# A change to a kernel

A Trainium2 kernel in raw Bass. Each change is traced through the code before it is run; then its result is given, and at the end why.

## The inputs

From the reference program:

~~~python
D_MODEL = 1024
BATCH = 1
SEQ = 512
DEPTH = 2
DEC_BATCH = 8
DEC_SEQ = 4
PAST_LEN = 4096
PAGE_SIZE = 128
POOL_WIDTH = 256
POOL_WINDOWS = (2, 4, 8, 16)
POOL_GROUPS = 4
POOL_GROUP_DIM = POOL_WIDTH // POOL_GROUPS
POOL_HIST = max(POOL_WINDOWS) - 1
CONV_WIDTH = 256
CONV_K = 31
CONV_HIST = CONV_K - 1
N_HEADS = 8
QK_NOPE = 64
QK_ROPE = 32
V_HEAD = 64
Q_LORA = 192
KV_LORA = 128
ROPE_BASE = 10000.0
Q_BLOCK = 128
SCONV_WIDTH = 256
SCONV_K = 3
SCONV_HIST = SCONV_K - 1
N_BRANCH = 4
IN_COLS = POOL_WIDTH + 2 * CONV_WIDTH + Q_LORA + KV_LORA + QK_ROPE + 3 * SCONV_WIDTH + N_BRANCH * D_MODEL
N_GROUPS = 4
EXPERTS_PER_GROUP = 4
N_EXPERTS = N_GROUPS * EXPERTS_PER_GROUP
TOP_K = 2
D_FF_EXPERT = 256
ALPHA = (2 * DEPTH) ** 0.25
BETA = (8 * DEPTH) ** -0.25
LN_EPS = 1e-5
RMS_EPS = 1e-6
kernel_name = 'hybrid_pool_conv_mla_shortconv_hmoe_step'
~~~

The reference program's inputs, by name, type and shape:

~~~text
x_prompt: float32 [1, 512, 1024]
x_sample: float32 [8, 4, 1024]
cache_ckv: float32 [2, 320, 128, 128]
cache_krope: float32 [2, 320, 128, 32]
state_pool: float32 [2, 8, 15, 256]
state_conv: float32 [2, 8, 30, 256]
state_sconv: float32 [2, 8, 2, 256]
page_table: int32 [8, 32]
ln1_g: float32 [2, 1024]
ln1_b: float32 [2, 1024]
ln2_g: float32 [2, 1024]
ln2_b: float32 [2, 1024]
w_in: float32 [2, 1024, 5984]
pool_w: float32 [2, 4, 64, 64]
pool_scale: float32 [2, 256]
conv_w: float32 [2, 31, 256]
conv_b: float32 [2, 256]
conv_ln_g: float32 [2, 256]
conv_ln_b: float32 [2, 256]
q_norm_g: float32 [2, 192]
kv_norm_g: float32 [2, 128]
w_uq: float32 [2, 192, 768]
w_uk: float32 [2, 128, 8, 64]
w_uv: float32 [2, 128, 8, 64]
sconv_w: float32 [2, 3, 256]
p_pool: float32 [2, 256, 1024]
p_conv: float32 [2, 256, 1024]
p_attn: float32 [2, 512, 1024]
p_sconv: float32 [2, 256, 1024]
w_o: float32 [2, 1024, 1024]
router_g: float32 [2, 1024, 4]
router_g_b: float32 [2, 4]
router_e: float32 [2, 1024, 16]
router_e_b: float32 [2, 16]
exp_w_gate: float32 [2, 16, 1024, 256]
exp_w_up: float32 [2, 16, 1024, 256]
exp_w_down: float32 [2, 16, 256, 1024]
~~~

## The kernel

This version passes the check below. Parts that the changes do not touch are left out, as marked.

~~~python
from contextlib import ExitStack
import concourse.bass as bass
from concourse import mybir
ALU = mybir.AluOpType
ACT = mybir.ActivationFunctionType
AX = mybir.AxisListType
F32 = mybir.dt.float32
I32 = mybir.dt.int32
P = 128
D = 1024
KD = D // P
SEQ = 512
DB = 8
DS = 4
HP = SEQ // 2
HS = DB * DS // 2
HN = HP + HS
N = 2 * HN
DEPTH = 2
PAGE = 128
NPAGE = 32
POOLW, POOLH = 256, 15
CONVW, CONVK, CONVH = 256, 31, 30
NH, NOPE, ROPE, VH = 8, 64, 32, 64
QL, KVL = 192, 128
# ... lines 26 to 30 left out
SCALE = (NOPE + ROPE) ** -0.5
NEG = -1e30
# ... lines 33 to 37 left out
SLOTS = 7
TAPS = CONVK + SCK
SLOT = 2048
LOADS = NPAGE // 8
# ... lines 42 to 50 left out
def due(k, sem, n):
    return sem, k.base.get(sem.num, 0) + n
class Chain:
    def __init__(self, k, engine, sem):
        self.k, self.engine, self.sem, self.n = k, engine, sem, 0
    def step(self, ins):
        ins.then_inc(self.sem, 1)
        self.n += 1
    def settle(self, behind=0):
        if self.n > behind:
            self.engine.wait_ge(*due(self.k, self.sem, self.n - behind))
# ... lines 62 to 66 left out
def fill(k, sp, pos, tiles, width, src):
    before = [p for p in range(pos) if p not in POS_SKIP]
    last = [n for n, p in enumerate(before) if p % SLOTS == pos % SLOTS]
# ... lines 70 to 99 left out
        def _(sp):
            for i in range(4):
                sp.dma_start(k.xin[:, i, :], k.d["x_prompt"][0, i * P:(i + 1) * P, :]).then_inc(k.s_x[i], 16)
            for h in range(2):
                sp.dma_start(k.xins[0:HS, h, :],
                             k.d["x_sample"][4 * h:4 * h + 4].rearrange("b t d -> (b t) d")).then_inc(k.s_x[4], 16)
            first_inputs(k, sp, 0)
        @block.scalar
        def _(act):
            act.dma_start(k.ident[:], k.d["c_ident"]).then_inc(k.z_out, 16)
            first_rows(k, act, 0)
            for dst, src in ((k.rot, k.d["c_rot"]), (k.sel, k.d["c_sel"]), (k.cos, k.d["c_cos"]), (k.sin, k.d["c_sin"]),
                             (k.pcnt, k.d["c_pcnt"]), (k.cmask, k.d["c_cmask"]), (k.nmask, k.d["c_nmask"]),
                             (k.row, k.d["c_row"])):
                act.dma_start(dst[:], src).then_inc(k.s_const, 16)
            pt = k.d["page_table"].rearrange("b n -> (b n)")[None, :]
            act.dma_start(k.pages[:], pt.broadcast_to([P, DB * NPAGE])).then_inc(k.s_const, 16)
            act.wait_ge(*due(k, k.s_set, 9))
            act.dma_start(k.rotrep[NOPE:HEADK, :], k.d["c_rotrep"]).then_inc(k.s_const, 16)
# ... lines 119 to 145 left out
        def _(pe):
            pe.wait_ge(*due(k, k.z_out, 16))
            for u in range(8):
                pe.wait_ge(*due(k, k.s_x[u // 2], 16))
                for j in range(4):
                    f = 4 * (u % 2) + j
                    t = nc.tensor.transpose(k.ps[:, u, j * P:(j + 1) * P], k.xin[:, u // 2, f * P:(f + 1) * P], k.ident[:])
                t.then_inc(k.s_xt, 1)
            pe.wait_ge(*due(k, k.s_x[4], 32))
            for h in range(2):
                pe.wait_ge(*due(k, k.s_xc, h + 1))
                for f in range(KD):
                    t = nc.tensor.transpose(k.ps[:, h, f * HS:(f + 1) * HS], k.xins[0:HS, h, f * P:(f + 1) * P],
                                            k.ident[0:HS, 0:HS])
                t.then_inc(k.s_xt, 1)
        @block.vector
        def _(dve):
            for u in range(8):
                dve.wait_ge(*due(k, k.s_xt, u + 1))
                i, g = u // 2, u % 2
                nc.vector.tensor_copy(k.xT[:, 4 * g:4 * g + 4, i // 2, (i % 2) * P:(i % 2 + 1) * P],
                                      k.ps[:, u, :].rearrange("p (f n) -> p f n", f=4)).then_inc(k.s_xc, 1)
            for h in range(2):
                dve.wait_ge(*due(k, k.s_xt, 9 + h))
                nc.vector.tensor_copy(k.xT[:, :, h, HP:HN],
                                      k.ps[:, h, 0:KD * HS].rearrange("p (f n) -> p f n", f=KD)).then_inc(k.s_xc, 1)
def nc_block(nc):
    def run(body):
        with nc.Block() as block:
            body(block)
    return run
# ... lines 177 to 197 left out
    page, late, at = k.idxt[:, 0:DB * PAIRS], k.idxt[:, 16:17], k.idxt[:, 17:20]
# ... lines 199 to 225 left out
    for name, at, n in ROWS:
        queue.dma_start(k.prow[at:at + n, :], d[name][one].rearrange("a (c p) -> (a c) p", p=P)).then_inc(k.s_prm, 16)
    for at, lo, n, out in ((40, 0, P, 0), (41, P, QL - P, 0), (41, 0, 2 * P - QL, QL - P)):
# ... lines 229 to 240 left out
def project(k, l, n2):
    nc, d, ps = k.nc, k.d, k.ps
    @nc_block(nc)
    def _(block):
        @block.sync
        def _(sp):
# ... lines 247 to 265 left out
            sp.dma_start(d["new_pool_sample"][one, :, 0:POOLH - DS], d["state_pool"][one, :, DS:POOLH]).then_inc(k.s_kept, 16)
            sp.dma_start(d["new_conv_sample"][one, :, 0:CONVH - DS], d["state_conv"][one, :, DS:CONVH]).then_inc(k.s_kept, 16)
# ... lines 268 to 275 left out
        def _(act):
# ... lines 277 to 284 left out
            for u, (name, c, pos) in enumerate(A_UNITS):
# ... lines 286 to 295 left out
                elif name == "qa":
# ... lines 297 to 301 left out
                    last = nc.scalar.activation(k.qa[0:r, c], src[0:r], ACT.Identity, scale=k.prm[0:r, 40 + c:41 + c])
                    if c == 1:
                        last = nc.scalar.copy(k.qa[r:m, c], src[r:m])
# ... lines 305 to 319 left out
        def _(pool):
            if l:
                pool.wait_ge(*due(k, k.s_rows, 16 * 9))
            pool.memset(k.up_p[:, :, 0:POOLH], 0.0).then_inc(k.a_zero, 1)
            pool.memset(k.glu_p[:, :, 0:CONVH], 0.0).then_inc(k.a_zero, 1)
            pool.memset(k.v_p[:, :, 0:SCH], 0.0).then_inc(k.a_zero, 1)
            pool.wait_ge(*due(k, k.a_zero, 3))
            pool.memset(k.qa[QL - P + ROPE:P, 1], 0.0).then_inc(k.a_zero, 1)
            pool.wait_ge(*due(k, k.a_zero, 4))
            pool.memset(k.sqq[QL - P:P, 1], 0.0).then_inc(k.a_zero, 1)
            if l:
                for t in (k.wuqn, k.wuqr):
                    pool.memset(t[QL - P:P, 1], 0.0).then_inc(k.a_zero, 1)
                pool.wait_ge(*due(k, k.a_zero, 7))
                forget_experts(k, pool)
# ... lines 335 to 387 left out
        def _(dve):
# ... lines 389 to 398 left out
            for c in range(2):
                for src, sums, view, t in ((k.up_p[:, c], k.wp, prompt, POOLH + SEQ), (k.up_s[:, c], k.ws, sample, POOLH + DS)):
                    last, step, i = src, 1, 0
                    for _ in range((2, 4)[c]):
# ... lines 403 to 421 left out
                        last, step, i = out, 2 * step, i + 1
# ... lines 423 to 446 left out
            for tap in range(SCK):
                for c in range(2):
                    for src, dst in zip(windows(k.v_p, k.v_s, c, tap), (prompt(k.cv[:, c]), sample(k.cv[:, c]))):
                        if tap == 0:
                            ch.step(v.tensor_scalar(dst, src, k.sw[:, c, 0:1], None, ALU.mult))
                        else:
                            ch.settle(3)
                            ch.step(v.scalar_tensor_tensor(dst, src, k.sw[:, c, tap:tap + 1], dst, ALU.mult, ALU.add))
# ... lines 455 to 467 stand in the diff
    at = bass.IndirectOffsetOnAxis(ap=k.idxr[:, row:row + 1], axis=0)
    pool.indirect_dma_start(k.ckr[c], None, k.kr_table, at).then_inc(k.c_inr[c], 16)
B_UNITS = (["krr:D", "kro:D", "qss:A", "kss:A", "cmean:D", "wuk:A", "qn0:A", "qn1:A", "cvar:A", "qn2:A", "qn3:A", "qr0:D", "qr1:D",
            "rot0:D", "rot1:D", "ql:D", "mix0:A", "mix1:A", "qrep:A"] + [f"kn{i}:A" for i in range(4)]
           + ["vv0:D", "vv1:A", "ckvn:A", "krn:D", "qdr:D"])
B_AT = {name.split(":")[0]: n for n, name in enumerate(B_UNITS)}
HEADK = NOPE + ROPE
def b_taken(engine, upto):
    return sum(name.endswith(engine) for name in B_UNITS[:upto])
def attend(k, l):
# ... lines 478 to 483 stand in the diff
        return bank(name)[0:m, :, 0:HN]
    def width(i):
        return (i // 4 + 1) * P
    @nc_block(nc)
    def _(block):
        @block.sync
        def _(sp):
# ... lines 491 to 494 left out
            for b in range(DB):
                h, r = b // 4, DS * (b % 4)
                for s, (out, a, z) in enumerate(((d["new_pool_sample"], POOLH - DS, POOLH), (d["new_conv_sample"], CONVH - DS, CONVH))):
                    sp.dma_start(out[one, b, a:z].rearrange("a t c -> (a t) c"), k.stail[r:r + DS, s, h, :]).then_inc(k.s_out, 16)
                sp.dma_start(d["new_sconv_sample"][one, b].rearrange("a t c -> (a t) c"), k.stail[r + DS - SCH:r + DS, 2, h, :]).then_inc(k.s_out, 16)
            sp.wait_ge(*due(k, k.b_A, b_taken("A", B_AT["ckvn"] + 1)))
            sp.wait_ge(*due(k, k.b_D, b_taken("D", B_AT["krn"] + 1)))
            for dst, full, part, w in ((d["new_ckv_prompt"], k.ckvn, None, KVL), (d["new_krope_prompt"], k.krn, None, ROPE)):
                for i in range(4):
                    sp.dma_start(dst[one, 0, i * P:(i + 1) * P].rearrange("a t c -> (a t) c"), full[:, i, :]).then_inc(k.s_out, 16)
# ... lines 505 to 515 stand in the diff
            for b in range(4):
                pool.wait_ge(*due(k, k.c_inr[b], 16))
                pool.wait_ge(*due(k, k.c_in[b], 16))
            for g in range(2):
                keys = prompt(k.krp[NOPE:HEADK])[:, None].broadcast_to([ROPE, 4, 2, HP])
# ... lines 521 to 532 stand in the diff
            def take(name):
                act.wait_ge(*due(k, k.b_mm, B_AT[name] + 1))
# ... lines 535 to 560 left out
            for c in range(2):
                s.activation(k.bb[:, c], k.yc[:, c], ACT.Silu, scale=k.prm[:, 36 + c:37 + c], bias=k.prm[:, 38 + c:39 + c]).then_inc(k.b_sq, 1)
# ... lines 563 to 577 left out
            for i in range(TURNS + 2):
                j = i - 2
                if j >= 0:
                    if j >= 1:
                        act.wait_ge(*due(k, k.c_v, j))
                    for e in range(2):
                        act.wait_ge(*due(k, k.c_t, 2 * j + e + 1))
                        s.copy(k.probT[:, e, 0:width(j)], ps[:, T + e, 0:width(j)]).then_inc(k.c_pt, 1)
                if i < TURNS:
                    act.wait_ge(*due(k, k.c_m, i + 1))
                    if i >= 3:
                        act.wait_ge(*due(k, k.c_t, 2 * (i - 2)))
# ... lines 590 to 595 stand in the diff
            v = nc.vector
            def take(name):
                dve.wait_ge(*due(k, k.b_mm, B_AT[name] + 1))
# ... lines 599 to 615 left out
            v.tensor_copy(k.krnew[:], k.krp[:, :, HP:HN]).then_inc(k.b_kr, 1)
# ... lines 617 to 619 left out
            v.tensor_scalar(k.rqp[:], k.rq[:, 0:4], SCALE, None, ALU.mult).then_inc(k.b_qn, 1)
            v.tensor_scalar(k.nrq[:], k.rq[:, 0:4], -SCALE, None, ALU.mult).then_inc(k.b_qn, 1)
# ... lines 622 to 624 left out
            v.scalar_tensor_tensor(k.ckvT[:], k.kva[:, 0], k.prm[:, 42:43], k.rk[:], ALU.mult, ALU.mult).then_inc(k.b_ckv, 1)
# ... lines 626 to 665 left out
            def divide(i):
                dve.wait_ge(*due(k, k.c_exp, 2 * i + 2))
                ch.step(v.reciprocal(k.rs[:, i, :], k.sm[:, i, :]))
                ch.settle()
                for e in range(2):
                    p = k.prob[:, i % 3, e, 0:width(i)]
                    v.tensor_scalar(p, p, k.rs[:, i, e:e + 1], None, ALU.mult).then_inc(k.c_on, 1)
# ... lines 673 to 678 stand in the diff
                s = ps[:, S + 2 * (i % 2):S + 2 * (i % 2) + 2, :]
                ch.step(v.tensor_tensor(s[:, :, w - P:w], s[:, :, w - P:w], k.cmask[:, None, :].broadcast_to([P, 2, P]), ALU.add))
                ch.settle()
                ch.step(v.tensor_reduce(k.mx[:, i, :], s[:, :, 0:w], AX.X, ALU.max))
                ch.settle()
                v.tensor_scalar(k.nm[:, i, :], k.mx[:, i, :], k.nrq[:, i // 4:i // 4 + 1], None, ALU.mult).then_inc(k.c_m, 1)
                if i >= 1:
# ... lines 686 to 694 stand in the diff
            def buffer(name):
# ... lines 696 to 780 left out
            def scores(i):
                qb, pair = i // 4, i % 4
                if i >= 2:
                    pe.wait_ge(*due(k, k.c_exp, 2 * (i - 1)))
                for e in range(2):
                    t = m.matmul(ps[:, S + 2 * (i % 2) + e, 0:width(i)], columns(k.q96[0:HEADK, 2 * pair + e], qb // 2, qb % 2),
                                 k.k96[0:HEADK, 2 * pair + e, 0:width(i)], start=True, stop=True)
                t.then_inc(k.c_s, 1)
            def values(j):
                qb, pair = j // 4, j % 4
                pe.wait_ge(*due(k, k.c_pt, 2 * j + 2))
                if qb >= 2 and pair == 0:
                    pe.wait_ge(*due(k, k.c_cc, qb - 1))
                for b in range(qb + 1):
                    for e in range(2):
                        n = 2 * pair + e
                        t = m.matmul(ps[VH * e:VH * e + VH, O + qb % 2, pair * P:(pair + 1) * P], k.vh[:, b, n * VH:(n + 1) * VH],
                                     k.probT[:, e, b * P:(b + 1) * P], start=(b == 0), stop=(b == qb), skip_group_check=True)
                t.then_inc(k.c_v, 1)
            def turn(j):
                for e in range(2):
                    pe.wait_ge(*due(k, k.c_on, 2 * j + e + 1))
                    if j >= 1:
                        pe.wait_ge(*due(k, k.c_pt, 2 * j - 1 + e))
# ... lines 805 to 856 stand in the diff
                                         start=(c == 0), stop=(c == BLOCKS), skip_group_check=True)
                t.then_inc(k.d_s, 1)
            def turn_probs(s, g):
                pe.wait_ge(*due(k, k.d_exp, s + 1))
# ... lines 861 to 887 stand in the diff
            pe.wait_ge(*due(k, k.d_pnc, 1))
            for h in range(2):
# ... lines 890 to 989 stand in the diff
    d, tiles = k.d, BRANCH_TILES[b]
    pos = POS_BRANCH + 2 * (NB * mp + b)
    p = (d["p_pool"], d["p_conv"], d["p_attn"], d["p_sconv"])[b]
    fill(k, sp, pos, tiles, 256, rows(p, l, tiles)[:, :, 256 * mp:256 * mp + 256])
    c = C_GATE + b * D + 256 * mp
    fill(k, sp, pos + 1, KD, 256, rows(d["w_in"], l, KD)[:, :, c:c + 256])
def merge(k, l):
    nc, d, ps = k.nc, k.d, k.ps
# ... lines 998 to 1009 left out
    def sums(n):
        used = BRANCH_TILES[units[n][1]] * 256
        free = [k.ring[:, place(n) % SLOTS, used + i * H * P:used + (i + 1) * H * P] for i in range((SLOT - used) // (H * P))]
        s1, s2, s4 = (free + [k.spare])[0:3]
        return [t.rearrange("p (k n) -> p k n", k=H) for t in (s1, s2, s4)]
    @nc_block(nc)
# ... lines 1016 to 1021 stand in the diff
                fill(k, sp, POS_WO + i, 2, D, rows(d["w_o"], l, KD)[:, 2 * i:2 * i + 2, :])
# ... lines 1023 to 1088 left out
        def _(pool):
            forget_caches(k, pool)
        @block.scalar
        def _(act):
            s = nc.scalar
            act.wait_ge(*due(k, k.e_cm, 1))
            s.copy(k.cc[:, :, :, HP:HN], ps[:, 7, 0:P].rearrange("p (i h n) -> p i h n", i=4, h=2)).then_inc(k.e_c, 1)
            for n in range(len(units)):
# ... lines 1097 to 1100 left out
                s.copy(p1, A).then_inc(k.e_k, 1)
# ... lines 1102 to 1104 left out
                s.copy(u2, A).then_inc(k.e_k, 1)
# ... lines 1106 to 1108 left out
                s.copy(u3, A).then_inc(k.e_k, 1)
# ... lines 1110 to 1198 left out
def norm_root(act, nc, k, s, i, r):
    act.wait_ge(*due(k, s.mv, i + 1))
    nc.scalar.activation(k.rn[0:r, i, 0:1], k.mv[0:r, i, 1:2], ACT.Sqrt, bias=k.eps[0:r, 0:1]).then_inc(s.sd, 1)
def norm_apply(act, nc, k, s, i, r, out=None):
    x = k.x1[0:r, i, :]
    act.wait_ge(*due(k, s.rs, i + 1))
    nc.scalar.activation(x if out is None else out, x, ACT.Identity, scale=k.rn[0:r, i, 0:1], bias=k.rn[0:r, i, 1:2]).then_inc(s.z, 1)
def experts(k, l, n1, n2):
    nc, d, ps = k.nc, k.d, k.ps
# ... lines 1208 to 1210 left out
    last = l == DEPTH - 1
# ... lines 1212 to 1216 left out
        at = set_of(g) * WSET
# ... lines 1218 to 1225 left out
    def _(block):
# ... lines 1227 to 1357 left out
        def _(pe):
# ... lines 1359 to 1422 left out
            def turn(t):
                pe.wait_ge(*due(k, k.g_in[t % 2], 16 * (t // 2 + 1)))
                if t >= 1:
                    pe.wait_ge(*due(k, k.m_xtc, t))
                x = k.xg[:, t % 2, :].rearrange("t (p k) -> t k p", k=KD)
                for f in range(KD):
                    i = m.transpose(ps[:, 4 + f // 4, (f % 4) * P:(f % 4 + 1) * P], x[:, f, :], k.ident[:])
                i.then_inc(k.m_xt, 1)
# ... lines 1431 to 1435 left out
            def gate_up(t):
# ... lines 1437 to 1443 left out
                for f in range(KD):
                    for r, g in parts(ORDER[t]):
                        i = m.matmul(ps[r, 6 + t % 2, :], k.xgT[:, t % 2, f, r], gate_up_of(g)[:, f], start=(f == 0), stop=(f == KD - 1),
                                     skip_group_check=True)
# ... lines 1448 to 1455 left out
            def down(t):
# ... lines 1457 to 1462 left out
                for j in range(2):
                    for half in range(2):
                        for r, g in parts(ORDER[t]):
                            i = m.matmul(ps[r, half, :], k.hT[:, t % 2, j, r], down_of(g)[:, j, 512 * half:512 * half + 512], start=(j == 0), stop=(j == 1),
                                         skip_group_check=True)
# ... lines 1468 to 1489 left out
        def _(act):
# ... lines 1491 to 1519 left out
            def keep_rows(t):
# ... lines 1521 to 1523 left out
                s.copy(k.xgT[:, t % 2].rearrange("p (b f) n -> p b (f n)", b=2), ps[:, 4:6, :]).then_inc(k.m_xtc, 1)
            def keep_out(t):
# ... lines 1526 to 1528 left out
                s.copy(k.out[:, t % 2, 0:512], ps[:, 0, :]).then_inc(k.m_yA, 1)
# ... lines 1530 to 1540 left out
            def turned(i, half=KD):
                c, r = TOKENS[i]
                act.wait_ge(*due(k, n2.t, i + 1))
                for f in range(half):
                    t = s.activation(flat[:, f, c:c + r], ps[:, 4 + 2 * (i % 2) + f // 4, (f % 4) * P:(f % 4) * P + r], ACT.Identity,
                                     scale=k.prm[:, f:f + 1], bias=k.prm[:, KD + f:KD + f + 1])
# ... lines 1547 to 1558 left out
        def _(dve):
            v = nc.vector
            ch = Chain(k, dve, k.m_chain)
            def step(ins):
                ch.step(ins)
                ch.settle()
# ... lines 1565 to 1567 left out
            v.tensor_reduce(k.brow[:], k.rb.rearrange("p f c -> p c f"), AX.X, ALU.add).then_inc(k.m_gr, 1)
# ... lines 1569 to 1716 left out
            if last:
                x = k.x1[0:TOKENS[4][1], 4, :]
                dve.wait_ge(*due(k, k.m_ln2, 16 * 4))
                dve.wait_ge(*due(k, n2.z, 5))
# ... lines 1721 to 1728 stand in the diff
    pool.dma_reset(range(first, first + len(k.pool_sems)))
    pool.sem_clear(range(first, first + len(k.pool_sems)))
def forget_experts(k, pool):
    first = k.pool_sems[0].num
    pool.dma_reset(range(first, first + len(k.pool_sems)))
    pool.sem_clear(range(first, first + len(k.pool_sems)))
class Tiles:
    pass
def build(nc, dram):
# ... lines 1738 to 1740 left out
    with ExitStack() as ctx:
        ctx.enter_context(nc.allow_non_contiguous_dma(reason="small parameters, features onto partitions"))
        def sb(name, shape, dt=F32):
# ... lines 1744 to 1750 stand in the diff
        k.ring = stream[:, 0:SLOTS * SLOT].rearrange("p (s n) -> p s n", s=SLOTS)
        k.ident, k.ones, k.rot = sb("ident", [P, P]), sb("ones", [P, P]), sb("rot", [P, P])
        k.rotrep, k.sel = sb("rotrep", [P, P]), sb("sel", [P, 4 * P])
        k.cos, k.sin, k.pcnt = sb("cos", [P, N]), sb("sin", [P, N]), sb("pcnt", [P, 2, 2, HN])
        k.cmask, k.nmask = sb("cmask", [P, P]), sb("nmask", [HS, DB, 32])
        k.row, k.pages, k.idx = sb("row", [P, 1 + 4 + 8]), sb("pages", [P, DB * NPAGE], I32), sb("idx", [P, DB * LOADS], I32)
# ... lines 1757 to 1771 left out
        at = 0
        def take(*shape):
            nonlocal at
            size = 1
            for x in shape:
                size *= x
            assert at + size <= ARENA, (at, shape)
            t = arena[:, at:at + size]
            at += size
            if len(shape) == 1:
                return t
            names = "abcd"[:len(shape)]
            return t.rearrange(f"p ({' '.join(names)}) -> p {' '.join(names)}", **dict(zip(names, shape)))
        k.xin, k.xins = take(4, D), take(2, D)
        at = 0
        k.pooled, k.y, k.dd = take(2, 2, HN), take(2, 2, HN), take(2, 2, HN)
        k.ckvT, k.ckvn, k.ckvs, k.krn, k.krs = take(2, HN), take(4, P), take(2, P), take(4, 32), take(2, 32)
# ... lines 1789 to 1791 left out
        at = shared
        k.lat = take(NH, 2, HS)
        at = shared + 4 * 2 * HN
        k.cc = take(4, 2, HN)
        queries = at
        at = shared + 4 * 2 * HN
        k.q96, k.k96 = take(NH, 2, HN), take(NH, 512)
        k.vh, k.qs, _, k.krnew = take(4, 512), take(DB, 32), take(2, P), take(2, HS)
        k.qrep = k.fifth[:, 0:5 * DB * 32].rearrange("p (c b n) -> p c b n", c=5, b=DB)
        work = at
        k.qa, k.kva, k.sqk, k.qr = take(2, 2, HN), take(1, 2, HN), take(2, HN), take(2, 2, HN)
        k.krp, k.qrs = take(2, HN), take(2, 2, HS)
        at = work + 3 * 2 * 512 + 2 * 512 + 4 * 32
        k.rqp, k.nrq, k.rq = take(4), take(4), take(36)
        at = queries + 4 * 2 * HN
        k.sqc, k.rk, k.rc = take(2, 2, HN), take(2, HN), take(2, HN)
        at = work - 2 * 2 * HN - DB * 32 - 2 * P - 2 * HS
        k.sqq = take(2, 2, HN)
        at = shared
# ... lines 1811 to 1817 left out
        k.kcat = take(3, 2, 2, HS)
        assert at <= work - 2 * 2 * HN - DB * 32 - 2 * P - 2 * HS
        at = early
        k.hpool, k.hconv, k.hsc, k.prow, k.crow = take(256), take(2, 256), take(256), take(P), take(256)
        at = work
# ... lines 1823 to 1839 stand in the diff
        k.part, k.spare, late = take(3, HN), take(4 * P), take(2, KD // 2, HN)
        at = queries
# ... lines 1842 to 1845 left out
        at = WSETS * WSET - STREAM
        k.lnp = take(2, D)
        assert at <= queries + 4 * 2 * HN
        at = queries + 4 * 2 * HN
        k.h, k.hT, k.sgf, k.out = take(2, FF), take(2, 2, P), take(2, FF), take(2, D)
        assert at <= queries + 4 * 2 * HN + KD * 2 * HN
        at = queries + 4 * 2 * HN
        k.cmp, k.here, k.into, k.sent = take(MORE, NE), take(2, 5, P), take(10, TILES), take(2, 5, 3, TILES)
        at = queries + 4 * 2 * HN + KD * 2 * HN
        k.x1 = take(5, D)
        at = queries + 4 * 2 * HN + 2 * FF + 2 * 2 * P + 2 * FF + 2 * D
# ... lines 1857 to 1860 left out
        k.b12, k.slotf, k.hot, k.which, k.off = take(2, 5), take(2, 5), take(2, 5, NE), take(MORE), take(NE)
# ... lines 1862 to 1871 left out
        k.valid, k.before = sb("valid", [P, 5]), sb("before", [P, P])
# ... lines 1873 to 1885 left out
        k.ckv_table = d["cache_ckv"].rearrange("l n (r j) c -> (l n r) (j c)", j=8)
        k.kr_table = d["cache_krope"].rearrange("l n (r j) c -> (l n r) (j c)", j=16)
        def sem(name):
            return ctx.enter_context(nc.semaphore(name))
        k.base, k.per_layer = {}, []
        def layer(name, count):
            k.per_layer.append((sem(name), count))
            return k.per_layer[-1][0]
        k.s_const, k.s_set, k.s_xt, k.s_xc, k.s_idx, k.s_rows, k.z_out = sem("s_const"), sem("s_set"), sem("s_xt"), sem("s_xc"), sem("s_idx"), sem("s_rows"), sem("z_out")
        k.s_x = [sem(f"s_x{i}") for i in range(5)]
# ... lines 1896 to 1901 left out
        k.c_s, k.c_t, k.c_v, k.c_m, k.c_exp = sem("c_s"), sem("c_t"), sem("c_v"), sem("c_m"), sem("c_exp")
        k.c_on, k.c_pt, k.c_ct, k.c_cc = sem("c_on"), sem("c_pt"), sem("c_ct"), sem("c_cc")
        k.d_sn, k.d_kr, k.d_kc, k.d_s, k.d_m, k.d_exp = layer("d_sn", 1), layer("d_kr", 32), layer("d_kc", 32), layer("d_s", 8), layer("d_m", 10), layer("d_exp", 8)
        k.d_fade, k.d_pt, k.d_ptc, k.d_pv, k.d_o = layer("d_fade", 8), layer("d_pt", 16), layer("d_ptc", 16), layer("d_pv", 16), layer("d_o", 9)
        k.d_pn, k.d_pnt, k.d_pnc, k.d_pvn, k.d_fin = layer("d_pn", 2), layer("d_pnt", 1), layer("d_pnc", 1), layer("d_pvn", 1), layer("d_fin", 2)
        k.d_ft, k.d_lat, k.d_chain = layer("d_ft", 2), layer("d_lat", 2), layer("d_chain", 31)
# ... lines 1908 to 1915 left out
        k.m_pos, k.m_slot, k.m_back, k.m_ids, k.m_ln2 = layer("m_pos", 1), layer("m_slot", 2), layer("m_back", 1), layer("m_ids", 1), sem("m_ln2")
# ... lines 1917 to 1921 left out
        k.w_dn = [layer(f"w_dn{i}", 16 * loads[i]) for i in range(WSETS)] + [k.s_x[1], k.s_xc]
# ... lines 1923 to 1930 stand in the diff
        k.o_in = [k.pool_sems[4 + 2 * i:6 + 2 * i] for i in range(WSETS + 2)]
        k.prompt_sems = [k.c_s, k.c_t, k.c_v, k.c_m, k.c_exp, k.c_on, k.c_pt, k.c_ct, k.c_cc]
# ... lines 1933 to 1935 left out
        n2.mv, n2.sd, n2.rs, n2.z, n2.x, n2.t, n2.c = k.prompt_sems[0:7]
        n2.p = k.prompt_sems[8]
        k.m_y4, k.m_y = k.prompt_sems[5], k.prompt_sems[7]
        k.m_td = k.prompt_sems[7]
# ... lines 1940 to 1943 left out
        k.base[k.w_gu[WSETS + 1].num], k.base[k.w_dn[WSETS + 1].num] = 16, 10
# ... lines 1945 to 1951 stand in the diff
                k.base[x.num] = k.base.get(x.num, 0) + n
# ... lines 1953 to 1956 left out
OUTS = [('y_prompt', (1, SEQ, D)), ('y_sample', (DB, DS, D)),
# ... lines 1958 to 1963 left out
def constants():
# ... lines 1965 to 1985 left out
    nmask = np.full((HS, DB, NH, DS), NEG, f)
# ... lines 1987 to 2012 left out
~~~

## The check

Each version is built for the chip and then run in the instruction-level simulator with its race detector on. The run must end, and the outputs must be finite and agree with the reference within bounds. A version can fail by a data race, a semaphore race, a deadlock, NaN or inf, wrong values, a read of memory that it has not written, or a refusal by the build. The simulator fills memory that was never written with NaN and refuses most reads of bytes that still belong to an earlier tile. The race detector takes semaphore waits and drains, with what follows from them, as order. Queue order serves between TensorE's matmuls and transposes, except in the row-tile case below; on another engine it does not order a compute instruction's write after an earlier compute instruction's read, whatever the distance. It also counts as data races, when nothing orders them, two engines on one PSUM bank and 32-partition quadrant, reads included; two matmuls from different row tiles of one tiling mode into one bank and quadrant; and two Pool instructions in which different Q7 cores both read or both write the same 16 partitions, the cores being counted from each operand's start partition. A wait on an engine's compute instruction covers its earlier compute instructions. Most reads of SBUF or PSUM bytes last written under another tensor's name are refused, padding included.

## Change 1, to the kernel above

~~~diff
--- before.py
+++ after.py
@@ -455,13 +455,15 @@
             ch.settle()
             v.tensor_tensor(k.dd[:], k.dd[:], k.cv[:], ALU.mult).then_inc(k.a_done, 1)
 STEPS = 8
-UNITS = 2 * STEPS
-BUFS = 3
-def load_keys(k, pool, s, b):
-    c = (s % BUFS) * 4 + b
+UNITS = 4 * STEPS
+KEEP = 15
+AHEAD = 12
+TURNED = 6
+def load_keys(k, pool, u):
+    s, b = u // 4, u % 4
     row = (4 * (s // LOADS) + b) * LOADS + s % LOADS
     at = bass.IndirectOffsetOnAxis(ap=k.idx[:, row:row + 1], axis=0)
-    pool.indirect_dma_start(k.ckv[:, s % BUFS, b, :], None, k.ckv_table, at).then_inc(k.c_in[c], 16)
+    pool.indirect_dma_start(k.ckv[u % KEEP], None, k.ckv_table, at).then_inc(k.c_in[u % KEEP], 16)
 def load_rotary(k, pool, p, b):
     c = (p % 2) * 4 + b
     row = (4 * (p // PAIRS) + b) * PAIRS + p % PAIRS
@@ -478,6 +480,12 @@
     nc, d, ps = k.nc, k.d, k.ps
     TURNS = 4 * 4
     S, T, O = 0, 4, 6
+    V, MISC = 6, 7
+    BLOCKS = KVL // 32
+    KEYS = 8 * 32
+    fresh = ps[:, S, KEYS:2 * KEYS]
+    def quadrant(b):
+        return slice(32 * b, 32 * b + 32)
     def bank(name):
         return ps[:, 2 * (B_AT[name] % 4):2 * (B_AT[name] % 4) + 2, :]
     def both(name, m=P):
@@ -505,11 +513,13 @@
             for dst, part in ((d["new_ckv_sample"], k.ckvs), (d["new_krope_sample"], k.krs)):
                 for h in range(2):
                     sp.dma_start(dst[one, 4 * h:4 * h + 4].rearrange("a b t c -> (a b t) c"), part[0:HS, h, :]).then_inc(k.s_out, 16)
+            sp.wait_ge(*due(k, k.d_pv, 2 * (STEPS - 2) + 2))
+            fill_branch(k, l, sp, 0, 0)
         @block.gpsimd
         def _(pool):
             for b in range(4):
                 load_rotary(k, pool, 0, b)
-                load_keys(k, pool, 0, b)
+                load_keys(k, pool, b)
             pool.wait_ge(*due(k, k.b_kr, 1))
             pool.wait_ge(*due(k, k.b_ckv, 1))
             pool.wait_ge(*due(k, k.b_z, 1))
@@ -521,12 +531,24 @@
                 nc.gpsimd.tensor_copy(k.k96[NOPE:HEADK, 4 * g:4 * g + 4].rearrange("p n (h t) -> p n h t", h=2), keys).then_inc(k.b_kk, 1)
             pool.wait_ge(*due(k, k.b_kk, 2))
             pool.wait_ge(*due(k, k.b_mm, B_AT["kn3"] + 1))
-            for s in range(1, BUFS):
-                for b in range(4):
-                    if s == 2:
-                        load_rotary(k, pool, 1, b)
-                    load_keys(k, pool, s, b)
-                    pool.wait_ge(*due(k, k.c_in[s * 4 + b], 16))
+            for u in range(4, AHEAD):
+                if u >= 8:
+                    load_rotary(k, pool, 1, u - 8)
+                load_keys(k, pool, u)
+                pool.wait_ge(*due(k, k.c_in[u], 16))
+            pool.wait_ge(*due(k, k.c_t, 2 * TURNS))
+            load_keys(k, pool, KEEP - 1)
+            pool.wait_ge(*due(k, k.c_v, TURNS))
+            for u in range(AHEAD, KEEP - 1):
+                load_keys(k, pool, u)
+            for u in range(KEEP, UNITS):
+                if u in (KEEP, KEEP + 8):
+                    pair = 2 + (u - KEEP) // 8
+                    pool.wait_ge(*due(k, k.d_kr, 8 * (pair - 1)))
+                    for b in range(4):
+                        load_rotary(k, pool, pair, b)
+                pool.wait_ge(*due(k, k.d_pv, 2 * ((u - KEEP) // 4) + 2))
+                load_keys(k, pool, u)
         @block.scalar
         def _(act):
             s = nc.scalar
@@ -590,6 +612,25 @@
                     for e in range(2):
                         s.activation(k.prob[:, i % 3, e, 0:width(i)], ps[:, S + 2 * (i % 2) + e, 0:width(i)], ACT.Exp, bias=k.nm[:, i, e:e + 1],
                                      scale=k.rqp[:, i // 4:i // 4 + 1], accum_out=k.sm[:, i, e:e + 1]).then_inc(k.c_exp, 1)
+            act.wait_ge(*due(k, k.d_m, 2))
+            for h in range(2):
+                s.activation(k.pn[:, h, :], k.sn[:, h, :], ACT.Exp, bias=k.nmx[:, h, 0:1], scale=SCALE, accum_out=k.sums[:, h, 0:1]).then_inc(k.d_pn, 1)
+            act.wait_ge(*due(k, k.c_t, 2 * TURNS))
+            for u in range(STEPS):
+                h, i = u // LOADS, u % LOADS
+                act.wait_ge(*due(k, k.d_m, u + 3))
+                if u >= 1:
+                    act.wait_ge(*due(k, k.d_pt, 2 * u))
+                s.activation(k.prob2.rearrange("p (j i n) -> p i j n", j=8, n=32), ps[:, 0:4, 0:KEYS].rearrange("p i (j n) -> p i j n", n=32),
+                             ACT.Exp, bias=k.nmx[:, h, i + 1:i + 2], scale=SCALE, accum_out=k.sums[:, h, i + 1:i + 2]).then_inc(k.d_exp, 1)
+                s.activation(k.fade[:, h, i:i + 1], k.mxs[:, h, i:i + 1], ACT.Exp, bias=k.nmx[:, h, i + 1:i + 2], scale=SCALE).then_inc(k.d_fade, 1)
+                for g in range(2):
+                    act.wait_ge(*due(k, k.d_pt, 2 * u + g + 1))
+                    if u == 0:
+                        act.wait_ge(*due(k, k.c_v, TURNS))
+                    else:
+                        act.wait_ge(*due(k, k.d_pv, 2 * u + g - 1))
+                    s.copy(k.pT[:, g].rearrange("p j n -> p (j n)"), ps[:, T + g, :]).then_inc(k.d_ptc, 1)
         @block.vector
         def _(dve):
             ch = Chain(k, dve, k.b_chD)
@@ -673,6 +714,34 @@
             def block_keep(qb):
                 dve.wait_ge(*due(k, k.c_v, 4 * qb + 4))
                 v.tensor_copy(columns4(k.cc, qb), ps[:, O + qb % 2, :].rearrange("p (i n) -> p i n", i=4)).then_inc(k.c_cc, 1)
+            ch2 = Chain(k, dve, k.d_chain)
+            def turn_rotary(s, b):
+                c = (s // 2 % 2) * 4 + b
+                if s >= 2:
+                    dve.wait_ge(*due(k, k.d_s, s - 1))
+                dve.wait_ge(*due(k, k.c_inr[c], 16 * (s // 4 + 1)))
+                v.transpose(k.krT[s % 2][:, b, :], k.ckr[c][:, KEYS * (s % 2):KEYS * (s % 2) + KEYS]).then_inc(k.d_kr, 1)
+            def turn_keys(u):
+                if u >= TURNED:
+                    dve.wait_ge(*due(k, k.d_s, (u - TURNED) // 4 + 1))
+                dve.wait_ge(*due(k, k.c_in[u % KEEP], 16 * (u // KEEP + 1)))
+                v.transpose(k.kT[:, u % TURNED, :], k.ckv[u % KEEP]).then_inc(k.d_kc, 1)
+            def gather_values(u):
+                h, i = u // LOADS, u % LOADS
+                dve.wait_ge(*due(k, k.d_fade, u + 1))
+                dve.wait_ge(*due(k, k.d_pv, 2 * u + 2))
+                dve.wait_ge(*due(k, k.d_o, u + 1))
+                v.scalar_tensor_tensor(k.outs[:, h, :], k.outs[:, h, :], k.fade[:, h, i:i + 1], ps[:, V, 0:P], ALU.mult, ALU.add).then_inc(k.d_o, 1)
+                if i == LOADS - 1:
+                    ch2.settle()
+                    ch2.step(v.reciprocal(k.sums[:, h, 0:1], k.sums[:, h, 0:1]))
+                    ch2.settle()
+                    dve.wait_ge(*due(k, k.d_o, u + 2))
+                    v.tensor_scalar(k.outs[:, h, :], k.outs[:, h, :], k.sums[:, h, 0:1], None, ALU.mult).then_inc(k.d_fin, 1)
+            def finish(h):
+                dve.wait_ge(*due(k, k.d_ft, h + 1))
+                v.tensor_copy(k.lat[:, :, h, :].rearrange("p n (b t) -> p b n t", t=DS),
+                              ps[:, MISC, 0:P].rearrange("p (b n t) -> p b n t", b=4, n=NH)).then_inc(k.d_lat, 1)
             for i in range(TURNS):
                 w = width(i)
                 dve.wait_ge(*due(k, k.c_s, i + 1))
@@ -686,9 +755,60 @@
                     divide(i - 1)
                 if i % 4 == 3 and i >= 7:
                     block_keep(i // 4 - 1)
+                if 4 <= i < 8:
+                    turn_rotary(0, i - 4)
             divide(TURNS - 1)
-            block_keep(2)
+            turn_keys(0)
+            turn_keys(1)
+            dve.wait_ge(*due(k, k.d_sn, 1))
+            ch2.step(v.tensor_copy(k.maskT[:], fresh[:, 32:32 + HS]))
+            ch2.settle()
+            for h in range(2):
+                ch2.step(v.tensor_tensor(k.sn[:, h, :], fresh[:, h * HS:(h + 1) * HS], k.maskT[:], ALU.add))
+            ch2.settle()
+            for h in range(2):
+                ch2.step(v.reduce_max(k.mxs[:, h, 0:1], k.sn[:, h, :], AX.X))
+            ch2.settle()
+            for h in range(2):
+                v.tensor_scalar(k.nmx[:, h, 0:1], k.mxs[:, h, 0:1], -SCALE, None, ALU.mult).then_inc(k.d_m, 1)
+            turn_keys(2)
+            turn_keys(3)
             block_keep(3)
+            dve.wait_ge(*due(k, k.c_t, 2 * TURNS))
+            for b in range(4):
+                turn_rotary(1, b)
+            turn_keys(4)
+            dve.wait_ge(*due(k, k.d_pnt, 1))
+            v.tensor_copy(k.pnT[0:HS].rearrange("p h n -> p (h n)"), ps[0:HS, MISC, 2 * P:4 * P]).then_inc(k.d_pnc, 1)
+            turn_keys(5)
+            for u in range(STEPS):
+                h, i = u // LOADS, u % LOADS
+                dve.wait_ge(*due(k, k.d_s, u + 1))
+                ch2.step(v.tensor_reduce(k.top[:, u:u + 1], ps[:, 0:4, 0:KEYS], AX.XY, ALU.max))
+                ch2.settle()
+                ch2.step(v.tensor_tensor(k.mxs[:, h, i + 1:i + 2], k.mxs[:, h, i:i + 1], k.top[:, u:u + 1], ALU.max))
+                ch2.settle()
+                v.tensor_scalar(k.nmx[:, h, i + 1:i + 2], k.mxs[:, h, i + 1:i + 2], -SCALE, None, ALU.mult).then_inc(k.d_m, 1)
+                if u == 0:
+                    dve.wait_ge(*due(k, k.d_pvn, 1))
+                    v.tensor_copy(k.outs[:].rearrange("p h n -> p (h n)"), ps[:, V, 0:2 * P]).then_inc(k.d_o, 1)
+                if u + 1 < STEPS:
+                    turn_keys(4 * u + 6)
+                    turn_keys(4 * u + 7)
+                if u >= 1:
+                    gather_values(u - 1)
+                dve.wait_ge(*due(k, k.d_fade, u + 1))
+                ch2.settle()
+                ch2.step(v.scalar_tensor_tensor(k.sums[:, h, 0:1], k.sums[:, h, 0:1], k.fade[:, h, i:i + 1], k.sums[:, h, i + 1:i + 2], ALU.mult, ALU.add))
+                if u + 2 < STEPS:
+                    for b in range(4):
+                        turn_rotary(u + 2, b)
+                    turn_keys(4 * u + 8)
+                    turn_keys(4 * u + 9)
+                if u == LOADS + 1:
+                    finish(0)
+            gather_values(STEPS - 1)
+            finish(1)
         @block.tensor
         def _(pe):
             m = nc.tensor
@@ -805,52 +925,29 @@
                     for b in range(j // 4 + 1):
                         t = m.transpose(ps[:, T + e, b * P:(b + 1) * P], k.prob[:, j % 3, e, b * P:(b + 1) * P], k.ident[:])
                     t.then_inc(k.c_t, 1)
-            for i in range(TURNS + 3):
-                if i < TURNS:
-                    scores(i)
-                if 0 <= i - 3:
-                    values(i - 3)
-                if 0 <= i - 2 < TURNS:
-                    turn(i - 2)
-def attend_sample(k, l):
-    nc, ps = k.nc, k.ps
-    PT, V, MISC = 4, 6, 7
-    BLOCKS = KVL // 32
-    KEYS = 8 * 32
-    def quadrant(b):
-        return slice(32 * b, 32 * b + 32)
-    @nc_block(nc)
-    def _(block):
-        @block.sync
-        def _(sp):
-            for x in k.prompt_sems:
-                sp.sem_clear(x)
-            sp.wait_ge(*due(k, k.d_pv, 2 * (STEPS - BUFS) + 2))
-            fill_branch(k, l, sp, 0, 0)
-        @block.gpsimd
-        def _(pool):
-            for s in range(BUFS, STEPS):
-                pool.wait_ge(*due(k, k.d_pv, 2 * (s - BUFS) + 2))
-                for b in range(4):
-                    load_keys(k, pool, s, b)
-                if s % 2 == 1 and s + 1 < STEPS:
-                    pool.wait_ge(*due(k, k.d_kr, 4 * (s - 1)))
+            def new_scores():
+                pe.wait_ge(*due(k, k.c_exp, 2 * TURNS - 2))
+                m.transpose(fresh[:, 32:32 + HS], k.nmask[0:HS, 0:4].rearrange("p b q -> p (b q)"), k.ident[0:HS, 0:HS])
+                for h in range(2):
                     for b in range(4):
-                        load_rotary(k, pool, (s + 1) // 2, b)
-        @block.tensor
-        def _(pe):
-            m = nc.tensor
-            def scores(s):
+                        out = fresh[quadrant(b), h * HS:(h + 1) * HS]
+                        m.matmul(out, k.qs[:, 4 * h + b, :], k.ckvT[:, h, HP:HN], start=True, stop=False, skip_group_check=True)
+                        t = m.matmul(out, k.qrep[0:32, BLOCKS, 4 * h + b, :], k.krnew[0:32, h, :], start=False, stop=True, skip_group_check=True)
+                t.then_inc(k.d_sn, 1)
+            def cache_scores(s):
                 h = s // LOADS
                 pe.wait_ge(*due(k, k.d_kr, 4 * s + 4))
                 pe.wait_ge(*due(k, k.d_kc, 4 * s + 4))
                 if s >= 1:
                     pe.wait_ge(*due(k, k.d_exp, s))
+                else:
+                    pe.wait_ge(*due(k, k.d_m, 2))
+                    pe.wait_ge(*due(k, k.c_exp, 2 * TURNS))
                 for c in range(BLOCKS + 1):
                     for i in range(4):
                         for b in range(4):
                             if c < BLOCKS:
-                                keys = k.kT[quadrant(i), s % 2, b, :].rearrange("p (j c n) -> p c j n", j=8, n=32)[:, c]
+                                keys = k.kT[quadrant(i), (4 * s + b) % TURNED, :].rearrange("p (j c n) -> p c j n", j=8, n=32)[:, c]
                             else:
                                 keys = k.krT[s % 2][quadrant(i), b, :]
                             t = m.matmul(ps[quadrant(b), i, 0:KEYS], k.qrep[quadrant(i), c, 4 * h + b, :], keys,
@@ -861,27 +958,31 @@
                 if s >= 1:
                     pe.wait_ge(*due(k, k.d_ptc, 2 * s + g - 1))
                 for j in range(4):
-                    t = m.transpose(ps[:, PT + g, j * P:(j + 1) * P], k.prob2[:, s % 2, (4 * g + j) * P:(4 * g + j + 1) * P], k.ident[:])
+                    t = m.transpose(ps[:, T + g, j * P:(j + 1) * P], k.prob2[:, (4 * g + j) * P:(4 * g + j + 1) * P], k.ident[:])
                 t.then_inc(k.d_pt, 1)
-            def values(s, g):
+            def cache_values(s, g):
                 pe.wait_ge(*due(k, k.d_ptc, 2 * s + g + 1))
                 pe.wait_ge(*due(k, k.d_o, s + 1))
                 for j in range(4):
                     for b in range(4):
-                        t = m.matmul(ps[quadrant(b), V, 0:P], k.pT[:, g, j, quadrant(b)], k.ckv[:, s % BUFS, b, (4 * g + j) * P:(4 * g + j + 1) * P],
+                        t = m.matmul(ps[quadrant(b), V, 0:P], k.pT[:, g, j, quadrant(b)], k.ckv[(4 * s + b) % KEEP][:, (4 * g + j) * P:(4 * g + j + 1) * P],
                                      start=(g == 0 and j == 0), stop=(g == 1 and j == 3), skip_group_check=True)
                 t.then_inc(k.d_pv, 1)
             def finish(h):
                 pe.wait_ge(*due(k, k.d_fin, h + 1))
                 m.transpose(ps[:, MISC, 0:P], k.outs[:, h, :], k.ident[:]).then_inc(k.d_ft, 1)
-            m.transpose(ps[:, MISC, 32:32 + HS], k.nmask[0:HS, 0:4].rearrange("p b q -> p (b q)"), k.ident[0:HS, 0:HS])
-            for h in range(2):
-                for b in range(4):
-                    out = ps[quadrant(b), MISC, h * HS:(h + 1) * HS]
-                    m.matmul(out, k.qs[:, 4 * h + b, :], k.ckvT[:, h, HP:HN], start=True, stop=False, skip_group_check=True)
-                    t = m.matmul(out, k.qrep[0:32, BLOCKS, 4 * h + b, :], k.krnew[0:32, h, :], start=False, stop=True, skip_group_check=True)
-            t.then_inc(k.d_sn, 1)
+            for i in range(TURNS + 3):
+                if i < TURNS:
+                    scores(i)
+                if 0 <= i - 3:
+                    values(i - 3)
+                if 0 <= i - 2 < TURNS:
+                    turn(i - 2)
+                if i == TURNS:
+                    new_scores()
+            cache_scores(0)
             pe.wait_ge(*due(k, k.d_pn, 2))
+            pe.wait_ge(*due(k, k.c_cc, 4))
             for h in range(2):
                 t = m.transpose(ps[0:HS, MISC, 2 * P + h * P:2 * P + (h + 1) * P], k.pn[:, h, :], k.ident[:])
             t.then_inc(k.d_pnt, 1)
@@ -890,100 +991,15 @@
                 for b in range(4):
                     t = m.matmul(ps[quadrant(b), V, h * P:(h + 1) * P], k.pnT[0:HS, h, quadrant(b)], k.ckvs[0:HS, h, :], start=True, stop=True, skip_group_check=True)
             t.then_inc(k.d_pvn, 1)
-            scores(0)
             for s in range(STEPS):
                 if s + 1 < STEPS:
-                    scores(s + 1)
+                    cache_scores(s + 1)
                 for g in range(2):
                     turn_probs(s, g)
                 for g in range(2):
-                    values(s, g)
+                    cache_values(s, g)
                 if s == LOADS:
                     finish(0)
-            finish(1)
-        @block.scalar
-        def _(act):
-            s = nc.scalar
-            act.wait_ge(*due(k, k.d_m, 2))
-            for h in range(2):
-                s.activation(k.pn[:, h, :], k.sn[:, h, :], ACT.Exp, bias=k.nmx[:, h, 0:1], scale=SCALE, accum_out=k.sums[:, h, 0:1]).then_inc(k.d_pn, 1)
-            for u in range(STEPS):
-                h, i = u // LOADS, u % LOADS
-                act.wait_ge(*due(k, k.d_m, u + 3))
-                if u >= 2:
-                    act.wait_ge(*due(k, k.d_pt, 2 * u - 2))
-                s.activation(k.prob2[:, u % 2, :].rearrange("p (j i n) -> p i j n", j=8, n=32), ps[:, 0:4, 0:KEYS].rearrange("p i (j n) -> p i j n", n=32),
-                             ACT.Exp, bias=k.nmx[:, h, i + 1:i + 2], scale=SCALE, accum_out=k.sums[:, h, i + 1:i + 2]).then_inc(k.d_exp, 1)
-                s.activation(k.fade[:, h, i:i + 1], k.mxs[:, h, i:i + 1], ACT.Exp, bias=k.nmx[:, h, i + 1:i + 2], scale=SCALE).then_inc(k.d_fade, 1)
-                for g in range(2):
-                    act.wait_ge(*due(k, k.d_pt, 2 * u + g + 1))
-                    if u >= 1:
-                        act.wait_ge(*due(k, k.d_pv, 2 * u + g - 1))
-                    s.copy(k.pT[:, g].rearrange("p j n -> p (j n)"), ps[:, PT + g, :]).then_inc(k.d_ptc, 1)
-        @block.vector
-        def _(dve):
-            ch = Chain(k, dve, k.d_chain)
-            v = nc.vector
-            def turn(s):
-                if s >= 2:
-                    dve.wait_ge(*due(k, k.d_s, s - 1))
-                for b in range(4):
-                    c = (s // 2 % 2) * 4 + b
-                    dve.wait_ge(*due(k, k.c_inr[c], 16 * (s // 4 + 1)))
-                    v.transpose(k.krT[s % 2][:, b, :], k.ckr[c][:, KEYS * (s % 2):KEYS * (s % 2) + KEYS]).then_inc(k.d_kr, 1)
-                    dve.wait_ge(*due(k, k.c_in[(s % BUFS) * 4 + b], 16 * (s // BUFS + 1)))
-                    v.transpose(k.kT[:, s % 2, b, :], k.ckv[:, s % BUFS, b, :]).then_inc(k.d_kc, 1)
-            turn(0)
-            dve.wait_ge(*due(k, k.d_sn, 1))
-            ch.step(v.tensor_copy(k.maskT[:], ps[:, MISC, 32:32 + HS]))
-            ch.settle()
-            for h in range(2):
-                ch.step(v.tensor_tensor(k.sn[:, h, :], ps[:, MISC, h * HS:(h + 1) * HS], k.maskT[:], ALU.add))
-            ch.settle()
-            for h in range(2):
-                ch.step(v.reduce_max(k.mxs[:, h, 0:1], k.sn[:, h, :], AX.X))
-            ch.settle()
-            for h in range(2):
-                v.tensor_scalar(k.nmx[:, h, 0:1], k.mxs[:, h, 0:1], -SCALE, None, ALU.mult).then_inc(k.d_m, 1)
-            dve.wait_ge(*due(k, k.d_pnt, 1))
-            v.tensor_copy(k.pnT[0:HS].rearrange("p h n -> p (h n)"), ps[0:HS, MISC, 2 * P:4 * P]).then_inc(k.d_pnc, 1)
-            dve.wait_ge(*due(k, k.d_pvn, 1))
-            v.tensor_copy(k.outs[:].rearrange("p h n -> p (h n)"), ps[:, V, 0:2 * P]).then_inc(k.d_o, 1)
-            turn(1)
-            def gather_values(u):
-                h, i = u // LOADS, u % LOADS
-                dve.wait_ge(*due(k, k.d_fade, u + 1))
-                dve.wait_ge(*due(k, k.d_pv, 2 * u + 2))
-                dve.wait_ge(*due(k, k.d_o, u + 1))
-                v.scalar_tensor_tensor(k.outs[:, h, :], k.outs[:, h, :], k.fade[:, h, i:i + 1], ps[:, V, 0:P], ALU.mult, ALU.add).then_inc(k.d_o, 1)
-                if i == LOADS - 1:
-                    ch.settle()
-                    ch.step(v.reciprocal(k.sums[:, h, 0:1], k.sums[:, h, 0:1]))
-                    ch.settle()
-                    dve.wait_ge(*due(k, k.d_o, u + 2))
-                    v.tensor_scalar(k.outs[:, h, :], k.outs[:, h, :], k.sums[:, h, 0:1], None, ALU.mult).then_inc(k.d_fin, 1)
-            def finish(h):
-                dve.wait_ge(*due(k, k.d_ft, h + 1))
-                v.tensor_copy(k.lat[:, :, h, :].rearrange("p n (b t) -> p b n t", t=DS),
-                              ps[:, MISC, 0:P].rearrange("p (b n t) -> p b n t", b=4, n=NH)).then_inc(k.d_lat, 1)
-            for u in range(STEPS):
-                h, i = u // LOADS, u % LOADS
-                dve.wait_ge(*due(k, k.d_s, u + 1))
-                ch.step(v.tensor_reduce(k.top[:, u:u + 1], ps[:, 0:4, 0:KEYS], AX.XY, ALU.max))
-                ch.settle()
-                ch.step(v.tensor_tensor(k.mxs[:, h, i + 1:i + 2], k.mxs[:, h, i:i + 1], k.top[:, u:u + 1], ALU.max))
-                ch.settle()
-                v.tensor_scalar(k.nmx[:, h, i + 1:i + 2], k.mxs[:, h, i + 1:i + 2], -SCALE, None, ALU.mult).then_inc(k.d_m, 1)
-                if u >= 1:
-                    gather_values(u - 1)
-                if u + 2 < STEPS:
-                    turn(u + 2)
-                dve.wait_ge(*due(k, k.d_fade, u + 1))
-                ch.settle()
-                ch.step(v.scalar_tensor_tensor(k.sums[:, h, 0:1], k.sums[:, h, 0:1], k.fade[:, h, i:i + 1], k.sums[:, h, i + 1:i + 2], ALU.mult, ALU.add))
-                if u == LOADS + 1:
-                    finish(0)
-            gather_values(STEPS - 1)
             finish(1)
 BRANCH_TILES = [2, 2, 4, 2]
 def fill_branch(k, l, sp, mp, b):
@@ -1016,6 +1032,8 @@
     def _(block):
         @block.sync
         def _(sp):
+            for x in k.prompt_sems:
+                sp.sem_clear(x)
             for n in range(1, 4 * NB):
                 fill_branch(k, l, sp, n // NB, n % NB)
             for i in range(4):
@@ -1721,8 +1739,8 @@
                 step(v.tensor_tensor(x, x, k.lnp[0:TOKENS[4][1], 0, :], ALU.mult))
                 v.tensor_tensor(x, x, k.lnp[0:TOKENS[4][1], 1, :], ALU.add).then_inc(k.m_y, 1)
 def forget_caches(k, pool):
-    for i in range(BUFS * 4):
-        pool.wait_ge(*due(k, k.c_in[i], 16 * len(range(i // 4, STEPS, BUFS))))
+    for i in range(KEEP):
+        pool.wait_ge(*due(k, k.c_in[i], 16 * len(range(i, UNITS, KEEP))))
     for i in range(2 * 4):
         pool.wait_ge(*due(k, k.c_inr[i], 32))
     first = k.pool_sems[0].num
@@ -1744,7 +1762,7 @@
             return ctx.enter_context(nc.sbuf_tensor(name, shape, dt))
         k.ps = ctx.enter_context(nc.psum_tensor("ps", [P, 8, 512], F32))
         k.xT = sb("xT", [P, KD, 2, HN])
-        STREAM = max(SLOTS * SLOT, BUFS * 4 * 10 * P)
+        STREAM = max(SLOTS * SLOT, AHEAD * 10 * P)
         ARENA = 22528
         space = sb("space", [P, STREAM + ARENA])
         stream, arena = space[:, 0:STREAM], space[:, STREAM:STREAM + ARENA]
@@ -1823,17 +1841,18 @@
         k.prob, k.probT = take(3, 2, 512), take(2, 512)
         k.mx, k.nm, k.sm, k.rs = (take(16, 2) for _ in range(4))
         at = work
-        kr1, k.prob2, k.pT = take(4, 256), take(2, 1024), take(2, 4, P)
+        kr1, k.prob2, last, k.pT = take(4, 256), take(1024), take(1024), take(2, 4, P)
+        at = work + 3 * 2 * 512 + 2 * 512 + 4 * 32 + 4 + 4 + 36
         k.mxs, k.nmx, k.sums, k.fade, k.top = take(2, 5), take(2, 5), take(2, 5), take(2, 4), take(STEPS)
         at = queries
-        k.kT = take(2, 4, 1024)
+        k.kT, more = take(TURNED, 1024), take(2, 1024)
         assert at <= work - DB * 32 - 2 * P - 2 * HS
         at = shared + NH * 2 * HS
         kr0, k.outs, k.pnT, k.maskT, k.sn, k.pn = take(4, 256), take(2, P), take(2, P), take(HS), take(2, HS), take(2, HS)
         assert at <= shared + 4 * 2 * HN
         k.krT = [kr0, kr1]
-        k.ckv = stream[:, 0:BUFS * 4 * 8 * P].rearrange("p (s b n) -> p s b n", s=BUFS, b=4)
-        rotary = stream[:, BUFS * 4 * 8 * P:BUFS * 4 * 10 * P].rearrange("p (c n) -> p c n", c=6)
+        k.ckv = [stream[:, i * 8 * P:(i + 1) * 8 * P] for i in range(AHEAD)] + [more[:, 0], more[:, 1], last]
+        rotary = stream[:, AHEAD * 8 * P:AHEAD * 10 * P].rearrange("p (c n) -> p c n", c=6)
         k.ckr = [rotary[:, i, :] for i in range(6)] + [sb("ckr6", [P, 512])[:], k.fifth[:, 1280:1792]]
         at = queries + 4 * 2 * HN
         k.merged, k.sg = take(KD, 2, HN), take(2, 2, 2, HN)
@@ -1923,8 +1942,8 @@
         for i in (WSETS, WSETS + 1):
             k.per_layer += [(k.w_gu[i], 32 * loads[i]), (k.w_dn[i], 16 * loads[i])]
         k.w_in = [layer(f"w_in{i}", n) for i, n in enumerate((112, 96, 96, 96, 112, 96, 112))]
-        k.c_in = [sem(f"c_in{i}") for i in range(BUFS * 4)]
-        k.c_inr = [sem(f"c_inr{i}") for i in range(BUFS * 4)]
+        k.c_in = [sem(f"c_in{i}") for i in range(KEEP)]
+        k.c_inr = [sem(f"c_inr{i}") for i in range(2 * 4)]
         k.pool_sems = k.c_in + k.c_inr
         assert [s.num for s in k.pool_sems] == list(range(k.c_in[0].num, k.c_in[0].num + len(k.pool_sems)))
         k.g_in, k.y_out = k.pool_sems[0:2], k.pool_sems[2:4]
@@ -1945,7 +1964,6 @@
         for l in range(DEPTH):
             project(k, l, norms[1])
             attend(k, l)
-            attend_sample(k, l)
             merge(k, l)
             experts(k, l, *norms)
             for x, n in k.per_layer:
~~~

### Trace

1. Hunks in order.
   - `load_keys` becomes per unit: `UNITS` 32, `KEEP` 15 slots, `AHEAD` 12, `TURNED` 6 kT slots.
   - `attend` gains V=6, MISC=7 and `fresh` = bank 0 columns 256:512.
   - sync: the branch fill moves in, behind d_pv 14. Pool: loads 4..31.
   - ACT: pn, cache exps, pT copies. DVE: turns, masks, gathers on `ch2`; the explicit `block_keep(2)` goes.
   - PE: `new_scores`, cache scores and values. `attend_sample` and its block boundary go.
   - `merge` sync clears prompt_sems. `forget_caches` counts, STREAM, arena places and semaphore lists change.

2. Space. STREAM was max(14336, 12·1280=15360) and stays 15360. Relative to `shared` (HN=272): q96 2176..6528, k96 6528..10624, vh 10624..12672, work 13216, queries 4352. kT takes 6·1024: 4352..10496. `more` is 10496..12544, so the sum is the old 8192 and ends before qs at 12672. mxs and its neighbours move to work+4268 and take 46 columns. The passing code already ends `rq` at that same address. `shared` is at least 3264+1504=4768, so the new end is at least 22298 of 22528. The lines between `krs` and `shared` are left out; only an unseen 231 or more columns would trip the assert.

3. Does kT overwrite live q96 or k96? `turn_keys(0)` follows `divide(15)`, and DVE waited c_s 16 before it. All prompt scores are finished. cc (2176..4352) overlies q96 heads 0..3 column for column; `block_keep(3)` waits c_v 16. Closed.

4. `prob` slots are work+0, 1024, 2048 and probT is work+3072. kr1 takes slot 0, prob2 slot 1, `last` slot 2, pT probT.
   - `turn_rotary(1)` is behind DVE's c_t 32.
   - prob2 is behind ACT's c_t 32.
   - `load_keys(k, pool, KEEP - 1)` is behind Pool's c_t 32.
   - pT at u=0 is behind c_v 16.
   - `more` (units 12, 13) overlies the k96 tail and vh; Pool waits c_v 16, after every score and value matmul.
   mxs no longer overlies mx. These all hold.

5. The removed block boundary: what orders qs, qrep, ckvT and krnew before `new_scores`? PE waits c_exp 30. That covers ACT's earlier instructions, and exp 14 waited c_m 15, which covers DVE's earlier `krnew` and `ckvT` writes. kr0, first written at i=4, lies at shared+256; the names that share it are in left-out lines, and DVE is by then behind c_s 5.

6. PSUM bank 0. `new_scores` runs at i=16; score 14 used banks 0,1 and score 15 uses 2,3. c_exp 30 covers exps 0..14, and the DVE reads of them. DVE reads `fresh` after d_sn 1. `cache_scores(0)` waits d_m 2 and c_exp 32, so the fresh reads and the bank 2,3 reads are finished.
   Bank 4/5: `turn_probs(0)` waits d_exp 1, which lies behind ACT's last probT copy. Banks 6/7: PE waits c_cc 4.
   Does c_cc reach 4? The loop calls `block_keep` at i=7, 11, 15 with 0, 1, 2, then `block_keep(3)`: exactly 4. The removed call was a second keep of block 2.

7. Startup cycle? DVE waits d_sn 1 after divide(15). PE needs c_on 30 for turn(14), from divide(14) at i=15, then c_exp 30. Both come earlier. ACT's j=15 needs values(14) and turn(15), which need c_on 32: given. `block_keep(3)` needs values(15), which needs c_pt 32: given by ACT's loop before it waits d_m. d_pnt needs `cache_scores(0)`: d_kr 4 (i=4..7), d_kc 4 (turns 0..3), d_m 2, then d_pn 2. No cycle.

8. Key turns. Before the loop: 0..5. u=0: 6,7,8,9. u=3: 18..21. u=5: 26..29. u=6: 30,31. All 32 are met once. Slot reuse: unit 6 waits d_s 1, unit 9 waits (3)//4+1=1, unit 21 waits 4, unit 31 waits 7; each is already required by `d_s u+1`. Loads: unit 15 waits d_pv 2 (step 0 values), unit 19 waits 4, unit 31 waits 10 (unit 16 belongs to step 4). DVE at u=3 turns 19 before gather(2); it needs values(1), which needs d_o 2 from gather(0) at u=1. At u=6 unit 31 needs values(4), which needs d_o 5 from gather(3) at u=4. Closed.

9. Rotary. Pair 2 loads at u=15 after d_kr 8, pair 3 at u=23 after d_kr 16, given by turns of steps 0,1 and 2,3. DVE's steps 4..7 wait c_inr 32. `turn_rotary(s)` waits d_s s-1 before reusing krT.

10. prob2 is now single. ACT waits d_pt 2u, the transposes of u-1, which ACT had already awaited for its copies. pT waits d_pv 2u-1 and 2u. V is held by d_o: outs copy 1, gathers to 9, as declared.

11. Layer counts. ch2: 1+2+2+24+2 = 31, as declared. d_m 10, d_kr 32, d_kc 32, d_fade 8 agree. `forget_caches`: i=0,1 give 48, others 32; actual units 0,15,30 and 1,16,31 match. c_inr gives 32. pool_sems falls from 24 to 23; o_in needs 8+2·WSETS, and 6144 words a set in this arena bounds WSETS well below 8.
   In-flight sharing: load u follows the turn of u-15 through d_pv, so no two transfers share a semaphore, which the Trainium skill's DMA page warns about.

12. Branch fill. At d_pv 14 only units 28..31 remain, in slots 13, 14, 0, 1; stream columns 0..2047 are ring slot 0. The old code kept ring slots 0..3 live when it filled, so its targets lie in 4..6. Rotary there was turned before d_s 8, which PE issued before values(6). The clearing of prompt_sems comes after the attend block ends, and the printed merge lines use none of them.

13. Weighing: nothing printed fails. The riskiest new accesses are the key gathers into live prompt buffers, closed by `pool.wait_ge(*due(k, k.c_v, TURNS))` and c_t 32. What remains is the unseen arena sum and the names over kr0. The forecast is a pass.

Verdict before the run: it passes the check (chance of passing: 82 in 100).

### Result

The version passed the check. It also gave the right result on a Trainium2 chip.

## Why change 1 passed

A near version failed with a data race:

~~~text
RaceCondition: Single-core race (core 0)
WRITE(space) without proper synchronization with prior op READ(space) which is PE instruction #558, but this WRITE is only synchronized with PE instructions through #557. The current op is SDMA packets on SWDGE queue 0 (qPoolDynamic) engines 0,1,2,3,4,5,6,7,8,9,10,11,12,13,14,15 (#20 on engine 0).
Prior Instruction I-2454 :  PE Matmult wait:S[c_cc]>=2 out=[dt.float32@ps_set+3584:[[4096, 64], [1, 128]]] in=[dt.float32@space_set+36416:[[37888, 128], [1, 128]], dt.float32@space_set+30752:[[37888, 128], [1, 64]]] start_tensor_calc=True stop_tensor_calc=False tile_size=(128, 64) tile_position=(0, 0) 
[cut]
~~~

From that version to this one:

~~~diff
--- before.py
+++ after.py
@@ -537,9 +537,9 @@
                 load_keys(k, pool, u)
                 pool.wait_ge(*due(k, k.c_in[u], 16))
-            pool.wait_ge(*due(k, k.c_s, TURNS))
-            for u in range(AHEAD, AHEAD + 2):
+            pool.wait_ge(*due(k, k.c_t, 2 * TURNS))
+            load_keys(k, pool, KEEP - 1)
+            pool.wait_ge(*due(k, k.c_v, TURNS))
+            for u in range(AHEAD, KEEP - 1):
                 load_keys(k, pool, u)
-            pool.wait_ge(*due(k, k.c_t, 2 * TURNS))
-            load_keys(k, pool, AHEAD + 2)
             for u in range(KEEP, UNITS):
                 if u in (KEEP, KEEP + 8):
~~~

Key units 12 and 13 land in `more[:, 0]` and `more[:, 1]`, columns 10496 to 12544 counted from `shared` in the arena. That range overlies the tail of `k96` and nearly all of `vh` (10624 to 12672). `vh` is read by the value matmuls, and PE issues `values(i - 3)` after `scores(i)`, so the last scores say nothing about the reads of `values(12)` to `values(15)`. The line that keeps the gathers away is `pool.wait_ge(*due(k, k.c_v, TURNS))`, placed before `for u in range(AHEAD, KEEP - 1)`. `c_v` is raised by the last matmul of each `values(j)`, so 16 covers every read of `vh` and, with PE's order, of `k96`.

The near version waited `c_s` 16 there. Its message names a write to `space` by a SWDGE transfer against a PE Matmult with `wait:S[c_cc]>=2`, a 64-column stationary operand and a 128-column moving operand. Only `values` waits `c_cc` at `qb - 1`, so this is the first matmul of `values(12)` reading `k.vh` and `k.probT`. PE issues it after `scores(15)`, the last one that raises `c_s`. The deciding rule is the check's: a gather's write needs an order after another engine's earlier read, from semaphore waits and drains with what follows from them. Unit 14, in `last`, replaces `prob` slot 2 and needs only the transposes, which `c_t` 32 covers.

The trace in hindsight. The forecast was right. Step 4 decided it: it places `more` over the `k96` tail and `vh` and closes it with `c_v` 16, exactly the wait whose absence failed the near version. Step 11 contains one loose bound, "6144 words a set in this arena bounds WSETS well below 8", which rests on left-out values; the pass settles that the semaphore lists fit. The pass also settles step 2's unseen arena sum and step 5's doubt about the names over `kr0`. Step 12's statement that the printed merge lines use no prompt semaphore left the hidden ones open; the pass closes that for the simulator.

To carry over. When a gather is moved early into columns that a live phase still reads, find the last reader of each overlaid buffer in the engine's issue order and wait on the semaphore that this reader raises, not on one raised by an earlier stage of the same pipeline.
